# A change to a kernel

A Trainium2 kernel in Tile. Each change is traced through the code before it is run; then its result is given, and at the end why.

## The inputs

From the reference program:

~~~python
D_MODEL = 1024
BATCH = 1
SEQ = 256
DEPTH = 2
GRID_W = 64
CTX_LEN = 256
D_CONV = D_MODEL // 4
CONV_K = 3
D_GMLP = D_MODEL // 4
GMLP_GROUPS = 4
GMLP_CHUNK = 128
HEAD_DIM = 64
N_HEADS = D_MODEL // 128
N_KV_HEADS = N_HEADS // 4
Q_PER_KV = N_HEADS // N_KV_HEADS
WINDOW = 128
ATT_BLOCK = 128
ROPE_BASE = 10000.0
N_BRANCH = 3
D_FF_DENSE = ((8 * D_MODEL // 3) + 255) // 256 * 256
N_EXPERTS = 8
TOP_K = 2
D_FF_EXPERT = 7 * D_MODEL // 2
N_DENSE = (DEPTH + 1) // 2
N_MOE = DEPTH // 2
EPS = 1e-6
NEG_INF = -1e30
OFF_CONV = 0
OFF_GMLP = OFF_CONV + 3 * D_CONV
OFF_Q = OFF_GMLP + 2 * D_GMLP
OFF_K = OFF_Q + N_HEADS * HEAD_DIM
OFF_V = OFF_K + N_KV_HEADS * HEAD_DIM
OFF_GATE = OFF_V + N_KV_HEADS * HEAD_DIM
D_IN = OFF_GATE + N_BRANCH * D_MODEL
KV_W = N_KV_HEADS * HEAD_DIM
kernel_name = "hybrid_parallel_conv_gmlp_swa_moe_dit"
_drawn_inputs = setup_inputs
def setup_inputs(seed: int = 0) -> dict:
    key = jax.random.key(seed)
    ks = jax.random.split(key, 24)
    f32 = jnp.float32
    def nrm(k, shape, scale):
        return jax.random.normal(k, shape, f32) * scale
    D = D_MODEL
    return {
        "x": nrm(ks[0], (BATCH, SEQ, D), 1.0),
        "c": nrm(ks[1], (BATCH, D), 1.0),
        "ctx": nrm(ks[2], (BATCH, CTX_LEN, D), 1.0),
        "c_ctx": nrm(ks[3], (D,), 1.0),
        "w_mod": nrm(ks[4], (DEPTH, D, 6 * D), 0.5 * D ** -0.5),
        "b_mod": nrm(ks[5], (DEPTH, 6 * D), 0.01),
        "norm1_g": 1.0 + nrm(ks[6], (DEPTH, D), 0.05),
        "norm2_g": 1.0 + nrm(ks[7], (DEPTH, D), 0.05),
        "w_in": nrm(ks[8], (DEPTH, D, D_IN), D ** -0.5),
        "conv_w": nrm(ks[9], (DEPTH, CONV_K, D_CONV), CONV_K ** -0.5),
        "gmlp_ws": nrm(ks[10], (DEPTH, GMLP_GROUPS, GMLP_CHUNK, GMLP_CHUNK), GMLP_CHUNK ** -0.5),
        "gmlp_b": 1.0 + nrm(ks[11], (DEPTH, GMLP_GROUPS, GMLP_CHUNK), 0.05),
        "attn_sink": nrm(ks[12], (DEPTH, N_HEADS), 0.5),
        "w_br_conv": nrm(ks[13], (DEPTH, D_CONV, D), D_CONV ** -0.5),
        "w_br_gmlp": nrm(ks[14], (DEPTH, D_GMLP, D), D_GMLP ** -0.5),
        "w_br_attn": nrm(ks[15], (DEPTH, N_HEADS * HEAD_DIM, D), (N_HEADS * HEAD_DIM) ** -0.5),
        "w_out": nrm(ks[16], (DEPTH, D, D), D ** -0.5),
        "ffn_w_gu": nrm(ks[17], (N_DENSE, D, 2 * D_FF_DENSE), D ** -0.5),
        "ffn_w_d": nrm(ks[18], (N_DENSE, D_FF_DENSE, D), D_FF_DENSE ** -0.5),
        "moe_router": nrm(ks[19], (N_MOE, D, N_EXPERTS), D ** -0.5),
        "moe_w_gu": nrm(ks[20], (N_MOE, N_EXPERTS, D, 2 * D_FF_EXPERT), D ** -0.5),
        "moe_w_d": nrm(ks[21], (N_MOE, N_EXPERTS, D_FF_EXPERT, D), D_FF_EXPERT ** -0.5),
        "final_norm_g": 1.0 + nrm(ks[22], (D,), 0.05),
    }
def setup_inputs(seed=0):
    import zlib
    import numpy as np
    out = dict(_drawn_inputs(seed))
    spreads = {}
    factors = {'ctx': 11.53, 'gmlp_b': 4.459, 'attn_sink': 50.546}
    for name, (base, spread) in spreads.items():
        noise = np.random.default_rng([zlib.crc32(name.encode()), seed]).standard_normal(out[name].shape)
        drawn = base * np.exp(spread * noise) if base else spread * noise
        out[name] = __import__('jax').numpy.asarray(drawn.astype(out[name].dtype))
    for name, factor in factors.items():
        out[name] = (out[name] * factor).astype(out[name].dtype)
    return out
~~~

## The kernel

This version passes the check below. Parts that the changes do not touch are left out, as marked.

~~~python
import math
from contextlib import ExitStack
import numpy as np
import concourse.bass as bass
import concourse.tile as tile
from concourse import mybir
# ... lines 7 to 12 stand in the diff
OP = mybir.AluOpType
D = 1024
KD = 8
NT = 512
NX = 256
HD = 64
# ... lines 19 to 21 left out
NE = 8
FE = 3584
NS = FE // 512
SLOTS = 192
EPS = 1e-6
# ... lines 27 to 39 left out
CN_W = _o
# ... lines 41 to 44 left out
class Stream:
# ... lines 46 to 49 left out
        self.lead = 1
        self.held = []
    def add_raw(self, pool, tags):
        self.raw_slots += [(pool, t) for t in tags]
    def add_pairs(self, pool, tags):
        self.pair_slots += [(pool, t + "h", t + "l") for t in tags]
    def dma(self):
        while self.n_dma < len(self.chunks) and self.raw_slots:
            c = self.chunks[self.n_dma]
            c.slot = pool, tag = self.raw_slots.pop(0)
            c.raw = pool.tile([128, 2048], F32, name=tag)
            self.nc.sync.dma_start(c.raw[:, :c.cols], c.ap)
            self.n_dma += 1
# ... lines 63 to 77 left out
    def take(self, n=1):
        self.pair_slots += [c.pair for c in self.held]
        self.conv(self.n_take + n)
        got = self.chunks[self.n_take:self.n_take + n]
        self.held = list(got)
        self.n_take += n
        self.conv(self.n_take + self.lead)
        return got if n > 1 else got[0]
    def free(self, c):
        self.held.remove(c)
        self.pair_slots.append(c.pair)
        self.conv(self.n_take + self.lead)
@with_exitstack
def backbone_kernel(ctx, tc, xT, crow, small, const, moe_const, gmw, gmb, modk, modd, wa, wg2, wg4, wo, fgu, fd, mgu, mdn, fing, out):
    nc = tc.nc
    ctx.enter_context(tc.manual_schedule())
    glob = ctx.enter_context(tc.tile_pool(name="glob", bufs=1))
    layer_stack = ExitStack()
    body = layer_stack.enter_context(tc.tile_pool(name="body", bufs=1, side="right"))
    ps = layer_stack.enter_context(tc.tile_pool(name="ps", bufs=1, space=bass.MemoryType.PSUM))
    def psum(tag):
# ... lines 99 to 105 stand in the diff
    x = body.tile([128, KD, NT], F32, name="x")
    Hh = body.tile([128, KD, NT], F32R, name="Hh")
    Hl = body.tile([128, KD, NT], F32R, name="Hl")
    modv = glob.tile([128, 2, 2, 48], F32, name="modv")
    mcol = glob.tile([128, 2, 2, 48], F32, name="mcol")
    sq_acc = body.tile([128, NT], F32, name="sq_acc")
    ident = idn
    rot = cst[:, CN["rot"][0]:CN["rot"][1]]
    cos = cst[:, CN["cos"][0]:CN["cos"][1]]
    sin = cst[:, CN["sin"][0]:CN["sin"][1]]
    mask = cst[:, CN["mask"][0]:CN["mask"][1]].rearrange("p (i k) -> p i k", i=2)
    sv = {n: sml[:, a:b] for n, (a, b) in SM.items()}
# ... lines 118 to 135 left out
    mraw = {}
    def mod_load(i):
        if i < len(mod_order):
            l, j = mod_order[i]
            mraw[i] = rawp.tile([128, 2048], F32, name="mraw")
            nc.sync.dma_start(mraw[i], modd[l * 24 + j])
    def mod_piece(n, ts, last):
        l, j = mod_order[n]
        w = mraw[n].rearrange("p (t k) -> p t k", t=2)
        for t in ts:
            for v in range(2 if (l == 0 or j < 8) else 1):
                i = 2 * j + t
                for h in range(2):
                    o = (modv if h else mcol)[:, l, v, i:i + 1]
                    nc.vector.tensor_tensor_reduce(scr(), w[:, t, h * 512:(h + 1) * 512], crows[:, v, h * 512:(h + 1) * 512],
                                                   scale=1.0, scalar=mcol[:, l, v, i:i + 1] if h else 0.0,
# ... lines 152 to 163 left out
        for _ in range(min(n, len(background))):
# ... lines 165 to 168 left out
    def mod_add(l, a, b, nv):
        bm = sv["bmod"].rearrange("p (l i) -> p l i", l=2)
        for v in range(nv):
            nc.vector.tensor_tensor(modv[:, l, v, a * 8:b * 8], modv[:, l, v, a * 8:b * 8], bm[:, l, a * 8:b * 8], op=OP.add)
    def mod_scale(l, i, gname, nv):
        g = sv[gname].rearrange("p (l i) -> p l i", l=2)
        for v in range(nv):
            m = modv[:, l, v, i * 8:(i + 1) * 8]
            nc.vector.scalar_tensor_tensor(m, m, 1.0, g[:, l, :], op0=OP.add, op1=OP.mult)
# ... lines 178 to 180 left out
            nc.vector.tensor_scalar(m, m, 0.5, None, op0=OP.mult)
    def mcolumn(l, v, i, k):
        return modv[:, l, v, i * 8 + k:i * 8 + k + 1]
    st = Stream(nc, chunks)
    rawp = ctx.enter_context(tc.tile_pool(name="rawp", bufs=1))
    st.add_raw(rawp, ("raw0", "raw1"))
# ... lines 187 to 193 stand in the diff
        return glob.tile([128, n], dt, name="tiny", bufs=24)
    def rsqrt(nv, n):
        y, t = tiny(), tiny()
        nc.vector.tensor_scalar(y[:, :n].bitcast(I32), nv.bitcast(I32), -0.5, MAGIC, op0=OP.mult, op1=OP.add)
        for _ in range(3):
            nc.vector.tensor_tensor(t[:, :n], y[:, :n], y[:, :n], op=OP.mult)
            nc.vector.tensor_tensor(t[:, :n], t[:, :n], nv, op=OP.mult)
            nc.vector.scalar_tensor_tensor(y[:, :n], t[:, :n], 1.5, y[:, :n], op0=OP.add, op1=OP.mult)
        return y
    nc.sync.dma_start(sml, small)
    nc.sync.dma_start(idn, const[:, 0:128])
    nc.vector.memset(ones, 1.0)
    mk_stack = ExitStack()
    mkp = mk_stack.enter_context(tc.tile_pool(name="mkp", bufs=1))
    mkt = []
    def load_mk(j):
        mkt.append(mkp.tile([128, 2048], F32, name="mk", bufs=5))
        nc.sync.dma_start(mkt[j], modk[j])
    def square(k, n):
        s = scr()
        dst = sq_acc[:, :n] if k == 0 else s[:, :n]
# ... lines 215 to 218 left out
    def silu(dst, src, t):
        nc.scalar.activation(t, src, AF.Tanh, scale=0.5)
        nc.vector.scalar_tensor_tensor(t, t, 1.0, src, op0=OP.add, op1=OP.mult)
        nc.vector.tensor_scalar(dst, t, 0.5, None, op0=OP.mult)
# ... lines 223 to 232 left out
    for b in range(4):
        pr = psum("mm")
        for j in range(2):
            w = mkt[2 * b + j].rearrange("p (k n) -> p k n", k=4)
            for k in range(4):
                mm(pr[0:2, :], cTv[:, 4 * j + k, :], w[:, k, :], start=(j == 0 and k == 0), stop=(j == 1 and k == 3))
            if 2 * b + j < 3:
# ... lines 240 to 246 stand in the diff
            nc.tensor.transpose(pt[:, 2 * i:2 * i + 2], srow[:, i * 128:(i + 1) * 128], idn[0:2, 0:2])
        ptv = pt[:, 0:8].rearrange("p (i v) -> p i v", v=2)
        o = (8 + 4 * b) % 16
        for v in range(2):
            nc.vector.tensor_copy(modv[:, 0, v, o:o + 4], ptv[:, :, v])
        if b == 0:
            for k in range(KD):
                square(k, NT)
        if b == 1:
# ... lines 256 to 262 stand in the diff
    mod_load(0)
    def crows_silu():
        for h in range(4):
            cr = crows.rearrange("p v k -> p (v k)")[:, h * 512:(h + 1) * 512]
            silu(cr, cr, scr())
    def norm(l, n, ish, isc, h32=None):
        nt = n // 128
        ss = psum("pv")
        for i in range(nt):
            mm(ss[:, i:i + 1], sq_acc[:, i * 128:(i + 1) * 128], ones[:, 0:1], start=True, stop=True)
        v = tiny()
        nc.vector.tensor_scalar(v[:, :nt], ss[:, :nt], -0.5 / D, -0.5 * EPS, op0=OP.mult, op1=OP.add)
        r = rsqrt(v[:, :nt], nt)
        rb = psum("pv")
        for i in range(nt):
            mm(rb[:, i * 128:(i + 1) * 128], r[:, i:i + 1].to_broadcast([128, 128]), ident, start=True, stop=True)
        if ish is None:
            return rb
        ts, hs = {}, {}
# ... lines 282 to 304 left out
    def mixer(l):
        n = NT if l == 0 else NX
        nv = 2 if l == 0 else 1
        ns = n // NX
        rate = 1 if l == 0 else 0
        mix_stack = ExitStack()
        mp = mix_stack.enter_context(tc.tile_pool(name=f"mix{l}", bufs=1))
        mix = mp.tile([128, KD, n], F32, name="mix")
        q = {}
        yh, yl = {}, {}
# ... lines 315 to 323 left out
        def tick(cnt=1):
# ... lines 325 to 328 left out
        def block(c, col, width, nn, acts=None):
# ... lines 330 to 356 left out
        for j in range(2):
            c = st.take()
            for i in range(2):
# ... lines 360 to 363 left out
                if j == 0 and i == 0:
# ... lines 365 to 371 left out
                    pt = psum("tp")
# ... lines 373 to 379 left out
        def att_q(j):
# ... lines 381 to 384 left out
            src = q[t][:, s * NX:(s + 1) * NX]
# ... lines 386 to 404 left out
        def att_b(j):
# ... lines 406 to 408 left out
            mx, nm, den, es = tiny(), tiny(), tiny(), tiny()
            if s == 0:
                p = [scr(), scr()]
                for i in range(2):
                    nc.vector.tensor_tensor_reduce(p[i], u["s"][i], mask[:, i, :], scale=0.125, scalar=-1e30, op0=OP.add, op1=OP.max,
                                                   accum_out=mx[:, i:i + 1])
# ... lines 415 to 418 left out
            else:
# ... lines 420 to 424 left out
                for i in range(2):
                    nc.scalar.activation(p[:, i * NX:(i + 1) * NX], sc[:, i, :], AF.Exp, bias=nm[:, i:i + 1], scale=0.125,
                                         accum_out=den[:, i:i + 1])
# ... lines 428 to 434 left out
        def att_c(j):
# ... lines 436 to 439 left out
            for g in range(nk // 2):
                pt = psum("tp")
# ... lines 442 to 451 left out
        def att_d(j):
# ... lines 453 to 458 left out
            if t not in yh:
                yh[t] = mp.tile([128, n], F32R, name="q", bufs=5)
                yl[t] = mp.tile([128, n], F32R, name="yl", bufs=4)
# ... lines 462 to 480 left out
        for g in range(ns):
            pg = psum("mm")
            for i in range(2):
                o = pg[:, i * NX:(i + 1) * NX]
                ts = slice((2 * g + i) * 128, (2 * g + i + 1) * 128)
# ... lines 486 to 495 left out
            for i in range(2):
                bs = tiny()
# ... lines 498 to 527 left out
        def gate_pass(kb, ah, al, first, ticks):
            for d in range(KD):
# ... lines 530 to 535 left out
                tg = scr()
# ... lines 537 to 539 left out
                if first:
                    nc.vector.scalar_tensor_tensor(mix[:, d, :], tg[:, :n], 1.0, pb[:, :n], op0=OP.add, op1=OP.mult)
                else:
                    nc.vector.scalar_tensor_tensor(tg[:, :n], tg[:, :n], 1.0, pb[:, :n], op0=OP.add, op1=OP.mult)
                    nc.vector.tensor_tensor(mix[:, d, :], mix[:, d, :], tg[:, :n], op=OP.add)
                tick(ticks)
        gate_pass(2, lambda k: ygh[:, k, :], lambda k: ygl[:, k, :], True, 1)
        ych, ycl = [mp.tile([128, 2, n], F32R, name=nm) for nm in ("ybh", "ybl")]
        zt = []
        c = st.take()
        cc = []
        for i in range(2):
            p = block(c, i * 128, 128, n)
            t = scr()
            nc.scalar.copy(t[:, :n], p[:, :n])
            cc.append(t)
            tick()
        c = st.take()
        cw = sv["convw"].rearrange("p (l i j) -> p l i j", l=2, i=2)
# ... lines 559 to 565 stand in the diff
                                    p[:, :n].rearrange("p (s t) -> p s t", t=NX), op=OP.mult)
            t = cc[i][:, :n].rearrange("p (s t) -> p s t", t=NX)
            nc.vector.tensor_scalar(t, z[:, :ns, 0:NX], cw[:, l, i, 0:1], None, op0=OP.mult)
            for jj in range(1, 3):
                nc.vector.scalar_tensor_tensor(t, z[:, :ns, jj:jj + NX], cw[:, l, i, jj:jj + 1], t, op0=OP.mult, op1=OP.add)
            tick()
        c = st.take()
        for i in range(2):
# ... lines 574 to 576 left out
            nc.scalar.copy(ych[:, i, :], t)
            nc.vector.tensor_tensor(ycl[:, i, :], t, ych[:, i, :].bitcast(F32), op=OP.subtract)
            tick()
        gate_pass(2, lambda k: ych[:, k, :], lambda k: ycl[:, k, :], False, 1)
        while fill:
            tick()
        gate_pass(4, lambda k: yh[k][:, :], lambda k: yl[k][:, :], False, 0)
# ... lines 584 to 619 left out
    for hf in range(2):
        ah, al = {}, {}
        for f in range(11):
# ... lines 623 to 640 left out
            nc.scalar.copy(ah[f], t)
            nc.vector.tensor_tensor(al[f], t, ah[f].bitcast(F32), op=OP.subtract)
# ... lines 643 to 647 left out
        for d in range(8):
            c = st.take()
# ... lines 650 to 652 left out
            for s in range(2):
                xs = x[:, d, s * NX:(s + 1) * NX]
                nc.vector.scalar_tensor_tensor(xs, p[:, s * NX:(s + 1) * NX], mcolumn(0, s, 5, d), xs, op0=OP.mult, op1=OP.add)
            if hf == 1:
                square(d, NT)
            if hf == 0 or d < 5:
# ... lines 659 to 664 stand in the diff
    mod_scale(1, 4, "n2g", 1)
    mod_half(1, 2, 1)
    mod_half(1, 5, 1)
# ... lines 668 to 678 stand in the diff
    for k in range(KD):
        mm(pl[0:8, :NX], rt[:, k, :], h32[:, k, :], start=k == 0, stop=k == KD - 1)
    lt = scr()
    nc.scalar.copy(lt[0:8, :NX], pl[0:8, :NX])
    plt = psum("tp")
    for i in range(2):
        nc.tensor.transpose(plt[:, i * 8:i * 8 + 8], lt[0:8, i * 128:(i + 1) * 128], ident[0:8, 0:8])
    lg = mo.tile([128, 16], F32, name="lg")
    nc.vector.tensor_copy(lg, plt[:, 0:16])
    tmh = mo.tile([128, 2, D], F32R, name="tmh")
    tml = mo.tile([128, 2, D], F32R, name="tml")
    for i in range(2):
        for g in range(2):
            p = psum("sc")
            for k in range(4):
                nc.tensor.transpose(p[:, k * 128:(k + 1) * 128], h32[:, 4 * g + k, i * 128:(i + 1) * 128], ident)
            nc.scalar.copy(tmh[:, i, g * 512:(g + 1) * 512], p)
            nc.vector.tensor_tensor(tml[:, i, g * 512:(g + 1) * 512], p, tmh[:, i, g * 512:(g + 1) * 512].bitcast(F32), op=OP.subtract)
    sel = mo.tile([128, 2, 8], F32, name="sel")
    gates = mo.tile([128, 2, 8], F32, name="gates")
    for i in range(2):
# ... lines 700 to 704 left out
        nc.vector.tensor_scalar(sel[:, i, :], slots[:, 0:8], fi[:, 0:1], None, op0=OP.is_equal)
        nc.vector.tensor_scalar(oh, slots[:, 0:8], fi[:, 1:2], None, op0=OP.is_equal)
        nc.vector.tensor_tensor(w[:, 0:1], v8[:, 1:2], v8[:, 0:1], op=OP.subtract)
        nc.scalar.activation(w[:, 1:2], w[:, 0:1], AF.Exp)
        nc.vector.tensor_scalar(w[:, 2:3], w[:, 1:2], 1.0, None, op0=OP.add)
# ... lines 710 to 712 left out
        nc.vector.scalar_tensor_tensor(gates[:, i, :], oh, w[:, 4:5], gates[:, i, :], op0=OP.mult, op1=OP.add)
        nc.vector.tensor_tensor(sel[:, i, :], sel[:, i, :], oh, op=OP.add)
    prk = psum("tp")
    mm(prk[:, 0:8], ltri, sel[:, 0, :], start=True, stop=True)
    mm(prk[:, 8:16], ltri, sel[:, 1, :], start=True, stop=False)
    mm(prk[:, 8:16], ones, sel[:, 0, :], start=False, stop=True)
    mm(prk[:, 16:24], ones, sel[:, 0, :], start=True, stop=False)
    mm(prk[:, 16:24], ones, sel[:, 1, :], start=False, stop=True)
# ... lines 721 to 731 stand in the diff
            p = psum("sc")
            for k in range(4):
                nc.tensor.transpose(p[:, k * 128:(k + 1) * 128], x[:, 4 * g + k, i * 128:(i + 1) * 128], ident)
            nc.scalar.copy(xt[:, i, g * 512:(g + 1) * 512], p)
    g2r = mo.tile([128, D], F32, name="g2r")
    for g in range(2):
        p = psum("mm")
        for k in range(4):
            mm(p[:, k * 128:(k + 1) * 128], mcolumn(1, 0, 5, 4 * g + k).to_broadcast([128, 128]), ident, start=True, stop=True)
# ... lines 741 to 756 stand in the diff
    post, items, pieces = [], [], []
    def run_post():
        while post:
            post.pop(0)()
    def item(bank):
        f = items.pop(0) if items else None
        if f is not None:
            f(bank)
    def piece():
        if pieces:
            pieces.pop(0)()
# ... lines 768 to 774 stand in the diff
        for h, tm in enumerate((tmh, tml)):
            for i in range(2):
                mm(bank[:, h * NX:(h + 1) * NX], tm[:, i, d * 128:(d + 1) * 128], P[:, i, h * 128:h * 128 + NX], start=i == 0, stop=i == 1)
        o = X[e]["x"][:, d].rearrange("p (h t) -> p h t", h=2)
        b = bass.AP(tensor=bank.tensor, offset=bank.offset, ap=[list(bank.ap[0]), [320, 2], [1, SLOTS]])
        if d % 2:
            post.append(lambda: nc.scalar.copy(o, b))
        else:
            post.append(lambda: nc.vector.tensor_copy(o, b))
    def prep_g(e, bank):
        P = X[e]["P"].bitcast(F32)
        for s in range(2):
            for i in range(2):
                mm(bank[:, s:s + 1], P[:, i, s * 128:(s + 1) * 128], gates[:, i, e:e + 1], start=i == 0, stop=i == 1)
        X[e]["g"] = gs = mp.tile([128, 2], F32, name="gs", bufs=2)
        post.append(lambda: nc.vector.tensor_copy(gs, bank[:, 0:2]))
    def prep_t(e, bank):
        P = X[e]["P"].bitcast(F32)
        for s in range(2):
            for i in range(2):
                nc.tensor.transpose(bank[:, s * NX + i * 128:s * NX + (i + 1) * 128], P[:, i, s * 128:(s + 1) * 128], ident)
# ... lines 796 to 828 stand in the diff
    for d in range(KD):
        prep_x(0, d, (PU, PT)[d % 2])
        if d % 2:
            run_post()
    prep_g(0, PU)
    prep_t(0, PT)
# ... lines 835 to 878 stand in the diff
                xh, xl = xe[:, kk, 0:128], xe[:, kk, 256:384]
# ... lines 880 to 976 stand in the diff
            nc.vector.tensor_scalar(P[:, i, :], slots[:, 0:64], float(SLOTS), rank[:, i, e:e + 1], op0=OP.add, op1=OP.is_equal)
        xs = mp.tile([128, KD, 64], F32, name="Xe", bufs=2)
        for d in range(KD):
            for n, (tm, i) in enumerate((tm, i) for tm in (tmh, tml) for i in range(2)):
                mm(PO[:, 0:64], tm[:, i, d * 128:(d + 1) * 128].bitcast(F32), P[:, i, :], start=n == 0, stop=n == 3)
            nc.vector.tensor_copy(xs[:, d, :], PO[:, 0:64])
        for i in range(2):
            mm(PO[0:64, 0:1], P[:, i, :], gates[:, i, e:e + 1], start=i == 0, stop=i == 1)
        gs = mp.tile([128, 2], F32, name="gs", bufs=2)
# ... lines 986 to 992 stand in the diff
            nc.sync.dma_start(w, src)
            return w.rearrange("p (a c) -> p a c", c=512)
        for s in range(NS):
            for g, p in enumerate((PG, PU)):
                for j in range(2):
# ... lines 998 to 1000 left out
            tg = moe_scr("tg", 1)
            nc.scalar.activation(tg[0:64], PG[0:64], AF.Tanh, scale=0.5)
            nc.vector.scalar_tensor_tensor(tg[0:64], tg[0:64], 1.0, PG[0:64], op0=OP.add, op1=OP.mult)
            nc.vector.tensor_tensor(tg[0:64], tg[0:64], PU[0:64], op=OP.mult)
            for k in range(4):
                nc.tensor.transpose(PT[:, k * 64:(k + 1) * 64], tg[0:64, k * 128:(k + 1) * 128], ident[0:64, 0:64])
            h = mp.tile([128, 4, 64], F32, name="hs")
            nc.vector.tensor_copy(h.rearrange("p a b -> p (a b)"), PT[:, 0:256])
            for j in range(2):
                w = load(mdn[e, s, j])
# ... lines 1011 to 1039 stand in the diff
    rot = np.zeros((128, 128), f)
    for b in range(0, 128, 32):
        for i in range(16):
            rot[b + 16 + i, b + i] = -1.0
            rot[b + i, b + 16 + i] = 1.0
    row = np.repeat(np.arange(4), 64).astype(f)
    col = np.tile(np.arange(64), 4).astype(f)
    inv = (f(1.0) / np.power(f(10000.0), np.arange(0, 32, 2, dtype=f) / f(32))).astype(f)
    ar, ac = row[:, None] * inv[None, :], col[:, None] * inv[None, :]
    ang = np.concatenate([ar, ar, ac, ac], axis=-1)
    cos = np.cos(ang).astype(f).T
    sin = np.sin(ang).astype(f).T
    qi, kj = np.arange(NX)[:, None], np.arange(NX)[None, :]
    band = np.where(np.abs(qi - kj) <= 128, f(0.0), f(-1e30)).astype(f)
    mask = np.zeros((128, 2, NT), f)
# ... lines 1055 to 1063 stand in the diff
    def kmaj(w, width):
        K, N = w.shape
        return w.reshape(K // 128, 128, N // width, width).transpose(2, 1, 0, 3).reshape(N // width, 128, K // 128 * width)
    def cols(v):
        return v.reshape(-1, 128).T
    d = {}
    X = np.concatenate([i["x"][0], i["ctx"][0]], axis=0)
    d["xT"] = A(X.T.reshape(8, 128, 512).transpose(1, 0, 2).reshape(128, 4096))
    d["crow"] = A(np.concatenate([i["c"], i["c_ctx"][None, :]], axis=0))
    cT = np.stack([cols(i["c"][0]), cols(i["c_ctx"])], axis=-1).reshape(128, 16)
    cw = i["conv_w"].transpose(0, 2, 1).reshape(2, 2, 128, 3).transpose(2, 0, 1, 3).reshape(128, 12)
    sink = np.broadcast_to(i["attn_sink"].reshape(1, 16), (128, 16))
    router = i["moe_router"][0].reshape(8, 128, 8).transpose(1, 0, 2).reshape(128, 64)
    d["small"] = A(np.concatenate([cT, cols(i["norm1_g"].reshape(-1)), cols(i["norm2_g"].reshape(-1)), cols(i["b_mod"].reshape(-1)),
                                   cw, sink, router], axis=1))
    d["const"], d["moe_const"] = shape_constants()
# ... lines 1080 to 1111 left out
def kernel(**inputs):
# ... lines 1113 to 1117 left out
    for name in _INS:
        a = lay[name]
        arrays[f"in_{name}_dram"] = a
        args.append(nc.dram_tensor(f"in_{name}_dram", a.shape, mybir.dt.from_np(a.dtype), kind="ExternalInput").ap())
    args.append(nc.dram_tensor("out_0_dram", (NX, D), F32, kind="ExternalOutput").ap())
# ... lines 1123 to 1126 left out
~~~

## The check

Each version is built for the chip and then run in the instruction-level simulator with its race detector on. The run must end, and the outputs must be finite and agree with the reference within bounds. A version can fail by a data race, a semaphore race, a deadlock, NaN or inf, wrong values, a read of memory that it has not written, or a refusal by the build. The simulator fills memory that was never written with NaN and refuses most reads of bytes that still belong to an earlier tile. Tile gives a tile its slot at its first write; tiles of one tag take their slots in the order in which the code first writes them, while other ready work may be reordered; a deadlock over slots is found when the kernel is built.

## Change 1, to the kernel above

~~~diff
--- before.py
+++ after.py
@@ -7,6 +7,7 @@
 from concourse._compat import with_exitstack
 F32 = mybir.dt.float32
 F32R = mybir.dt.float32r
+BF16 = mybir.dt.bfloat16
 I32 = mybir.dt.int32
 U32 = mybir.dt.uint32
 AF = mybir.ActivationFunctionType
@@ -99,7 +100,7 @@
         bufs = {"mm": 3, "sc": 2, "tp": 2, "pv": 1}[tag]
         return ps.tile([128, 512], F32, name=tag, bufs=bufs)
     mm = nc.tensor.matmul
-    cst = body.tile([128, CN_W], F32, name="cst")
+    cst = body.tile([128, KD * NX], F32, name="cst")
     idn = glob.tile([128, 128], F32, name="idn")
     sml = glob.tile([128, SM_W], F32, name="sml")
     ones = glob.tile([128, 128], F32, name="ones")
@@ -187,7 +188,8 @@
     st.add_pairs(rawp, ("w0", "w1"))
     front_stack = ExitStack()
     front = front_stack.enter_context(tc.tile_pool(name="front", bufs=1, side="right"))
-    crows = front.tile([128, 2, D], F32, name="crows")
+    crow_stack = ExitStack()
+    crows = crow_stack.enter_context(tc.tile_pool(name="crows", bufs=1, side="right")).tile([128, 2, D], F32, name="crows")
     def scr(dt=F32):
         return front.tile([128, 512], dt, name="scr", bufs=10)
     def tiny(n=8, dt=F32):
@@ -240,7 +242,7 @@
                 load_mk(5 + 2 * b + j)
             if 2 * b + j in (1, 2):
                 st.dma()
-        srow = front.tile([2, 512], F32, name="srow", bufs=2)
+        srow = mkp.tile([2, 512], F32, name="srow", bufs=2)
         nc.scalar.copy(srow, pr[0:2, :])
         pt = psum("tp")
         for i in range(4):
@@ -256,7 +258,7 @@
             mod_add(0, 1, 2, 2)
             mod_scale(0, 1, "n1g", 2)
             st.conv(1)
-    nc.sync.dma_start(cst, const[:, 128:])
+    nc.sync.dma_start(cst[:, :CN_W], const[:, 128:])
     nc.sync.dma_start(crows, bass.AP(tensor=crow.tensor, offset=crow.offset, ap=[[0, 128], [1, 2 * D]]))
     mk_stack.close()
     mod_add(0, 0, 1, 2)
@@ -559,7 +561,7 @@
         L = NX + 2
         for i in range(2):
             p = block(c, i * 128, 128, n)
-            z = mp.tile([128, 2, L], F32, name="z", bufs=2)
+            z = mp.tile([128, ns, L], F32, name="z", bufs=2)
             nc.vector.memset(z[:, :ns, 0:1], 0.0)
             nc.vector.memset(z[:, :ns, L - 1:L], 0.0)
             nc.vector.tensor_tensor(z[:, :ns, 1:1 + NX], cc[i][:, :n].rearrange("p (s t) -> p s t", t=NX),
@@ -659,6 +661,13 @@
                 bg(1)
     ffn_stack.close()
     bg_until(1000)
+    crow_stack.close()
+    pre = ctx.enter_context(tc.tile_pool(name="pre", bufs=1))
+    st.add_raw(rawp, ("mraw",))
+    st.add_raw(pre, ("raw2", "raw3"))
+    st.add_pairs(pre, ("w2",))
+    st.lead = 2
+    st.dma()
     mod_add(1, 0, 2, 2)
     mod_add(1, 2, 6, 1)
     mod_scale(1, 1, "n1g", 2)
@@ -668,11 +677,10 @@
     norm(1, NT, 0, 1)
     mixer(1)
     mo = ctx.enter_context(tc.tile_pool(name="moe", bufs=1))
-    mst = mo.tile([128, 512], F32, name="mst")
+    mst = mo.tile([128, 256], F32, name="mst")
     nc.sync.dma_start(mst, moe_const)
-    ltri, slots = mst[:, 0:128], mst[:, 128:512]
-    h_stack = ExitStack()
-    h32 = h_stack.enter_context(tc.tile_pool(name="hp", bufs=1, side="right")).tile([128, KD, NX], F32, name="h32")
+    ltri, slots = mst[:, 0:128], mst[:, 128:256]
+    h32 = cst.rearrange("p (k t) -> p k t", k=KD)
     norm(1, NX, 3, 4, h32=h32)
     rt = sv["router"].rearrange("p (k e) -> p k e", k=8)
     pl = psum("mm")
@@ -721,11 +729,22 @@
     rank = mo.tile([128, 2, 8], F32, name="rank")
     nc.vector.tensor_scalar(rank, sel, -4096.0, 4096.0, op0=OP.mult, op1=OP.add)
     nc.vector.tensor_tensor(rank, rank, prk[:, 0:16].rearrange("p (i e) -> p i e", i=2), op=OP.add)
-    cnt = mo.tile([128, 9], I32, name="cnt")
-    most = tiny()
+    cnt = mo.tile([128, 25], I32, name="cnt")
+    most, full, half = tiny(), tiny(), tiny()
     nc.vector.tensor_copy(cnt[:, 0:8], prk[:, 16:24])
+    nc.vector.tensor_scalar(full, prk[:, 16:24], 64.0, None, op0=OP.is_gt)
+    nc.vector.tensor_scalar(half, prk[:, 16:24], 128.0, None, op0=OP.is_gt)
+    nc.vector.tensor_tensor(half, half, full, op=OP.subtract)
+    nc.vector.tensor_scalar(half, half, 1.0, None, op0=OP.add)
+    nc.vector.tensor_copy(cnt[:, 8:16], full)
+    nc.vector.tensor_copy(cnt[:, 16:24], half)
     nc.vector.tensor_reduce(most[:, 0:1], prk[:, 16:24], axis=mybir.AxisListType.X, op=OP.max)
-    nc.vector.tensor_copy(cnt[:, 8:9], most[:, 0:1])
+    nc.vector.tensor_copy(cnt[:, 24:25], most[:, 0:1])
+    rank_h = mo.tile([128, 2, 8], F32, name="rank_h")
+    for i in range(2):
+        nc.vector.scalar_tensor_tensor(rank_h[:, i, :], full, -128.0, rank[:, i, :], op0=OP.mult, op1=OP.add)
+    none = mo.tile([128, 8], BF16, name="none")
+    nc.vector.memset(none, 0.0)
     xt = mo.tile([128, 2, D], F32, name="xt")
     for i in range(2):
         for g in range(2):
@@ -741,16 +760,12 @@
         nc.scalar.copy(g2r[:, g * 512:(g + 1) * 512], p)
     acc = mo.tile([128, 2, D], F32, name="acc")
     nc.gpsimd.memset(acc, 0.0)
-    h_stack.close()
     front_stack.close()
     layer_stack.close()
     mp = ctx.enter_context(tc.tile_pool(name="moe2", bufs=1, side="right", reuse_waits="tile"))
     pm = ctx.enter_context(tc.tile_pool(name="pm", bufs=1, space=bass.MemoryType.PSUM, reuse_waits="tile"))
-    st.add_raw(rawp, ("mraw",))
-    st.add_raw(mp, ("rx", "ry"))
-    st.add_pairs(mp, ("v0", "v1"))
+    st.add_pairs(mp, ("w3",))
     st.lead = 4
-    st.dma()
     PG, PU, PO, PT = [pm.tile([128, 512], F32, name=nm) for nm in ("PG", "PU", "PO", "PT")]
     PY, PYO = [pm.tile([128, 2, 512], F32, name=nm) for nm in ("PY", "PYO")]
     X = {}
@@ -768,7 +783,10 @@
     def prep_p(e, bank=None):
         P = mp.tile([128, 2, 384], F32R, name="P")
         for i in range(2):
-            nc.vector.tensor_scalar(P[:, i, :], slots, rank[:, i, e:e + 1], None, op0=OP.is_equal)
+            wide = P[:, i, :].rearrange("p (a b) -> p a b", b=128)[:, 0:3:2, :]
+            nc.vector.tensor_scalar(wide, slots[:, None, :].to_broadcast([128, 2, 128]), rank[:, i, e:e + 1], None, op0=OP.is_equal)
+            side = P[:, i, 128:256].rearrange("p (a b) -> p a b", a=2)
+            nc.vector.tensor_scalar(side, slots[:, None, 0:64].to_broadcast([128, 2, 64]), rank_h[:, i, e:e + 1], None, op0=OP.is_equal)
         X[e] = dict(P=P, x=mp.tile([128, KD, 2 * SLOTS], F32R, name="Xe", bufs=2))
     def prep_x(e, d, bank):
         P = X[e]["P"]
@@ -796,33 +814,62 @@
         X[e]["T"] = pt = mp.tile([128, 2, NX], F32R, name="Pt", bufs=2)
         post.append(lambda: nc.scalar.copy(pt.rearrange("p a b -> p (a b)"), bank))
     def scale_y(e):
-        def go(nm, p, gs):
+        def go(nm, p, gs, cond):
             X[e][nm] = yh, yl = [mp.tile([128, D], F32R, name=nm + h) for h in "hl"]
-            def work():
-                src = p.rearrange("p a b -> p (a b)")
+            src = p.rearrange("p a b -> p (a b)")
+            with tc.If(cond > 0):
                 nc.scalar.mul(yh, src, gs)
                 nc.vector.scalar_tensor_tensor(yl, src, gs, yh.bitcast(F32), op0=OP.mult, op1=OP.subtract)
-            return work
         gs = X[e]["g"]
-        go("Y", PY, gs[:, 0:1])()
-        work = go("YO", PYO, gs[:, 1:2])
-        with tc.If(over[e] > 128):
-            work()
-    def scatter(e, i, g, bank):
+        go("Y", PY, gs[:, 0:1], full_[e])
+        go("YO", PYO, gs[:, 1:2], half_[e])
+    def scale_last():
+        e = NE - 1
+        gs = X[e]["g"]
+        ts = [moe_scr("to"), moe_scr("to")]
+        for nm, p, j, cond in (("Y", PY, 0, full_[e]), ("YO", PYO, 1, half_[e])):
+            X[e][nm] = yh, yl = [mp.tile([128, D], F32R, name=nm + h) for h in "hl"]
+            with tc.If(cond > 0):
+                for b in range(2):
+                    bs = slice(b * 512, (b + 1) * 512)
+                    nc.vector.scalar_tensor_tensor(ts[b], p[:, b, :], gs[:, j:j + 1], g2r[:, bs], op0=OP.mult, op1=OP.mult)
+                    nc.scalar.copy(yh[:, bs], ts[b])
+                for b in range(2):
+                    bs = slice(b * 512, (b + 1) * 512)
+                    nc.vector.tensor_tensor(yl[:, bs], ts[b], yh[:, bs].bitcast(F32), op=OP.subtract)
+    def residual(i, g):
+        a, r = (v[:, i, g * 512:(g + 1) * 512] for v in (acc, xt))
+        nc.gpsimd.tensor_tensor(a, a, g2r[:, g * 512:(g + 1) * 512], op=OP.mult)
+        nc.vector.tensor_tensor(r, r, a, op=OP.add)
+    def scatter(e, i, g, bank, dst=None):
         pt = X[e]["T"]
         ts, gs = slice(i * 128, (i + 1) * 128), slice(g * 512, (g + 1) * 512)
         def go(first, s, nm, last):
             for n, y in enumerate(X[e][nm]):
                 mm(bank, pt[:, s, ts], y[:, gs], start=first and n == 0, stop=last and n == 1)
-        with tc.If(over[e] > 128) as c:
-            go(True, 1, "YO", False)
-            go(False, 0, "Y", True)
+        with tc.If(full_[e] > 0) as c:
+            with tc.If(half_[e] > 0) as c2:
+                go(True, 1, "YO", False)
+                go(False, 0, "Y", True)
+            with c2.Else():
+                go(True, 0, "Y", True)
         with c.Else():
-            go(True, 0, "Y", True)
-        a = acc[:, i, gs]
+            go(True, 1, "YO", True)
+        a = (acc if dst is None else dst)[:, i, gs]
         post.append(lambda: nc.vector.tensor_tensor(a, a, bank, op=OP.add))
     def idle(bank):
-        mm(bank[:, 0:8], ident, ones[:, 0:8], start=True, stop=True)
+        mm(bank[0:8, 0:8], none, none, start=True, stop=True)
+    def modes(e, full, both, half, bank=None):
+        with tc.If(full_[e] > 0) as c:
+            full()
+            if both is not None:
+                with tc.If(half_[e] > 0) as c2:
+                    both()
+                if bank is not None:
+                    with c2.Else():
+                        idle(bank)
+        with c.Else():
+            half()
     def moe_scr(nm, bufs=2):
         return mp.tile([128, 512], F32, name=nm, bufs=bufs)
     prep_p(0)
@@ -835,44 +882,41 @@
     def turn(src):
         for k in range(4):
             nc.tensor.transpose(PT[:, k * 128:(k + 1) * 128], src[:, k * 128:(k + 1) * 128], ident)
-    def turn_o(src):
+    def turn_o(src, bank):
         for k in range(4):
-            nc.tensor.transpose(PT[:, k * 64:(k + 1) * 64], src[0:64, k * 128:(k + 1) * 128], ident[0:64, 0:64])
-    def turned():
-        hh, hl = [mp.tile([128, 4, 128], F32R, name=nm) for nm in ("hh", "hl")]
-        nc.scalar.copy(hh.rearrange("p a b -> p (a b)"), PT)
-        nc.vector.tensor_tensor(hl.rearrange("p a b -> p (a b)"), PT, hh.rearrange("p a b -> p (a b)").bitcast(F32), op=OP.subtract)
-        return hh, hl
-    def turned_o(e):
-        hs = mp.tile([128, 4, 128], F32R, name="hs")
-        p = PT[:, 0:256].rearrange("p (a b) -> p a b", a=4)
-        with tc.If(over[e] > 128):
+            nc.tensor.transpose(bank[:, k * 64:(k + 1) * 64], src[0:64, k * 128:(k + 1) * 128], ident[0:64, 0:64])
+    def turned(e):
+        hh, hl, hs = [mp.tile([128, 4, 128], F32R, name=nm) for nm in ("hh", "hl", "hs")]
+        def full():
+            nc.scalar.copy(hh.rearrange("p a b -> p (a b)"), PT)
+            nc.vector.tensor_tensor(hl.rearrange("p a b -> p (a b)"), PT, hh.rearrange("p a b -> p (a b)").bitcast(F32), op=OP.subtract)
+        def half(bank):
+            p = bank[:, 0:256].rearrange("p (a b) -> p a b", a=4)
             nc.scalar.copy(hs[:, :, 0:64], p)
             nc.vector.tensor_tensor(hs[:, :, 64:128], p, hs[:, :, 0:64].bitcast(F32), op=OP.subtract)
-        return hs
-    def two_chunks(go, go_o, over, none, bank, more=None, then=None):
+        modes(e, full, None, lambda: half(PT))
+        return hh, hl, hs, half
+    def two_chunks(e, go, go_o, dst, dst_o, bank, more=None, then=None):
         cs = st.take(2)
         run_post()
         piece()
-        go(0, cs[0])
-        with tc.If(over > 128) as c:
-            for j in range(2):
-                go_o(j, cs[j])
-            if more is not None:
-                more()
-        with c.Else():
-            idle(none)
-        if then is not None:
-            then()
-        st.free(cs[0])
-        run_post()
-        go(1, cs[1])
+        for j in range(2):
+            def both():
+                go_o(j, cs[j], dst_o)
+                if j == 0 and more is not None:
+                    more()
+            modes(e, lambda: go(j, cs[j], dst), both, lambda: go_o(j, cs[j], dst), dst_o)
+            if j == 0:
+                if then is not None:
+                    then()
+                st.free(cs[0])
+                run_post()
         item(bank)
     def expert_products(e, p, more=None, then=None):
         xe = X[e]["x"]
         def views(c):
             return [a.rearrange("p (k c) -> p k c", k=4) for a in (c.hi, c.lo)]
-        def go(j, c):
+        def go(j, c, p):
             h, l = views(c)
             for k in range(4):
                 kk = 4 * j + k
@@ -880,97 +924,97 @@
                 mm(p, xh, h[:, k, :], start=kk == 0, stop=False)
                 mm(p, xl, h[:, k, :], start=False, stop=False)
                 mm(p, xh, l[:, k, :], start=False, stop=kk == 7)
-        def go_o(j, c):
+        def go_o(j, c, p):
             for k in range(4):
                 kk = 4 * j + k
                 for n, w in enumerate(views(c)):
-                    mm(PO, xe[:, kk, 128:256], w[:, k, :], start=kk == 0 and n == 0, stop=kk == 7 and n == 1)
-        two_chunks(go, go_o, over[e], PO, PT, more, then)
-    def down(e, s, main, rest):
+                    mm(p, xe[:, kk, 128:256], w[:, k, :], start=kk == 0 and n == 0, stop=kk == 7 and n == 1)
+        two_chunks(e, go, go_o, p, PO, PT, more, then)
+    def down(e, s, h3):
+        hh, hl, hs, _ = h3
         def views(c):
             return [a.rearrange("p (f b c) -> p f b c", f=2, b=2) for a in (c.hi, c.lo)]
-        def go(j, c):
-            hh, hl = main
+        def go(j, c, p):
             h, l = views(c)
             for f in range(2):
                 ff = 2 * j + f
                 for b in range(2):
-                    mm(PY[:, b, :], hh[:, ff, :], h[:, f, b, :], start=s == 0 and ff == 0, stop=False)
-                    mm(PY[:, b, :], hl[:, ff, :], h[:, f, b, :], start=False, stop=False)
-                    mm(PY[:, b, :], hh[:, ff, :], l[:, f, b, :], start=False, stop=s == NS - 1 and ff == 3)
-        def go_o(j, c):
+                    mm(p[:, b, :], hh[:, ff, :], h[:, f, b, :], start=s == 0 and ff == 0, stop=False)
+                    mm(p[:, b, :], hh[:, ff, :], l[:, f, b, :], start=False, stop=False)
+                    mm(p[:, b, :], hl[:, ff, :], h[:, f, b, :], start=False, stop=s == NS - 1 and ff == 3)
+        def go_o(j, c, p):
             for f in range(2):
                 ff = 2 * j + f
                 for n, w in enumerate(views(c)):
                     for b in range(2):
-                        mm(PYO[:, b, :], rest[:, ff, :], w[:, f, b, :], start=s == 0 and ff == 0 and n == 0, stop=s == NS - 1 and ff == 3 and n == 1)
-        two_chunks(go, go_o, over[e], PYO[:, 0], PU)
-    def whole(dst):
-        nc.scalar.copy(dst[0:64], PO[64:128])
-        nc.vector.tensor_tensor(dst[0:64], dst[0:64], PO[0:64], op=OP.add)
+                        mm(PYO[:, b, :], hs[:, ff, :], w[:, f, b, :], start=s == 0 and ff == 0 and n == 0, stop=s == NS - 1 and ff == 3 and n == 1)
+        two_chunks(e, go, go_o, PY, PYO[:, 0], PU)
+    def whole(dst, p):
+        nc.scalar.copy(dst[0:64], p[64:128])
+        nc.vector.tensor_tensor(dst[0:64], dst[0:64], p[0:64], op=OP.add)
     engines = [mybir.EngineType.PE, mybir.EngineType.DVE, mybir.EngineType.Activation, mybir.EngineType.SP]
     def load_count(e, n):
         return nc.values_load(cnt[0:1, e:e + 1], engines=engines[:n], min_val=0, max_val=NX, skip_runtime_bounds_check_because="only compared")
-    over = []
+    full_, half_ = [], []
+    most_ = load_count(24, 4)
     t = None
     for n in range(NE * NS + 1):
         e, s = divmod(n, NS)
         d, ds = divmod(n - 1, NS)
         if s == 0 and e < NE:
-            over.append(load_count(e, 3))
+            full_.append(load_count(8 + e, 3))
+            half_.append(load_count(16 + e, 3))
             items += [None] * 4
             if e > 0:
                 items += [lambda bank, e=e, i=i, g=g: scatter(e - 1, i, g, bank) for i in range(2) for g in range(2)]
             else:
                 items += [None] * 4
-            if e + 1 < NE:
+            if e + 1 == NE:
+                items += [None] * 3 + [lambda bank, i=i, g=g: residual(i, g) for i in range(2) for g in range(2)]
+            else:
                 items += [None, lambda bank, e=e: prep_p(e + 1)]
                 items += [lambda bank, e=e, k=k: prep_x(e + 1, k, bank) for k in range(KD)]
                 items += [lambda bank, e=e: prep_g(e + 1, bank), lambda bank, e=e: prep_t(e + 1, bank)]
                 items += [None]
         got = {}
         if n > 0:
-            turn(t[0])
-            post.append(lambda: got.setdefault("m", turned()))
+            modes(d, lambda: turn(t[0]), None, lambda: turn_o(t[1], PT))
+            post.append(lambda: got.setdefault("h", turned(d)))
         def more():
-            turn_o(t[1])
+            turn_o(t[1], PG)
         def rest():
-            got.setdefault("o", turned_o(d))
+            if s == 0 or e == NE:
+                modes(d, lambda: None, more, lambda: idle(PT), PT)
+            modes(d, lambda: None, lambda: got["h"][3](PG), lambda: None)
         if e < NE:
             expert_products(e, PG)
             tg, to, uo = moe_scr("tg", 1), moe_scr("to"), moe_scr("uo", 1)
-            nc.scalar.activation(tg, PG, AF.Tanh, scale=0.5)
-            nc.vector.scalar_tensor_tensor(tg, tg, 1.0, PG, op0=OP.add, op1=OP.mult)
-            with tc.If(over[e] > 128):
-                whole(uo)
-                nc.scalar.activation(to[0:64], uo[0:64], AF.Tanh, scale=0.5)
-                nc.vector.scalar_tensor_tensor(to[0:64], to[0:64], 1.0, uo[0:64], op0=OP.add, op1=OP.mult)
-        if n > 0 and s == 0:
-            run_post()
-            with tc.If(over[d] > 128) as c:
-                more()
-            with c.Else():
-                idle(PT)
-            post.append(rest)
+            def full():
+                nc.scalar.activation(tg, PG, AF.Tanh, scale=0.5)
+                nc.vector.scalar_tensor_tensor(tg, tg, 1.0, PG, op0=OP.add, op1=OP.mult)
+            modes(e, full, lambda: whole(uo, PO), lambda: whole(uo, PG))
+            def gate():
+                with tc.If(half_[e] > 0):
+                    nc.scalar.activation(to[0:64], uo[0:64], AF.Tanh, scale=0.5)
+                    nc.vector.scalar_tensor_tensor(to[0:64], to[0:64], 1.0, uo[0:64], op0=OP.add, op1=OP.mult)
+            post.append(gate)
         if e < NE:
-            expert_products(e, PU, more if s else None, rest if s else None)
-            nc.vector.tensor_tensor(tg, tg, PU, op=OP.mult)
-            with tc.If(over[e] > 128):
-                whole(uo)
+            expert_products(e, PU, more if s else None, rest if n else None)
+            def last(u):
+                whole(uo, u)
                 nc.vector.tensor_tensor(to[0:64], to[0:64], uo[0:64], op=OP.mult)
+            modes(e, lambda: nc.vector.tensor_tensor(tg, tg, PU, op=OP.mult), lambda: last(PO), lambda: last(PU))
         else:
             run_post()
+            rest()
         if n > 0:
-            down(d, ds, got["m"], got["o"])
-            if ds == NS - 1:
+            down(d, ds, got["h"])
+            if ds == NS - 1 and e < NE:
                 pieces.append(lambda d=d: scale_y(d))
         t = (tg, to)
-    while pieces:
-        piece()
-    for i in range(2):
-        for g in range(2):
-            scatter(NE - 1, i, g, (PU, PT, PG, PO)[2 * i + g])
-    run_post()
+    finr = rawp.tile([128, 2048], F32, name="raw1")[:, :D]
+    nc.sync.dma_start(finr, bass.AP(tensor=fing.tensor, offset=fing.offset, ap=[[0, 128], [1, D]]))
+    scale_last()
     def spill(e):
         P = mp.tile([128, 2, 64], F32, name="P")
         for i in range(2):
@@ -986,7 +1030,7 @@
         nc.vector.tensor_copy(gs[0:64, 0:1], PO[0:64, 0:1])
         for i in range(2):
             nc.tensor.transpose(PT[0:64, i * 128:(i + 1) * 128], P[:, i, :], ident)
-        pt = mp.tile([128, NX], F32, name="Pt", bufs=2)
+        pt = mp.tile([128, NX], F32, name="Xe", bufs=2)
         nc.vector.tensor_copy(pt[0:64, :], PT[0:64, :NX])
         def load(src):
             w = rawp.tile([128, 2048], F32, name="raw0")
@@ -1011,29 +1055,42 @@
                 for f in range(2):
                     for b in range(2):
                         mm(PY[0:64, b, :], h[:, 2 * j + f, :], w[:, 2 * f + b, :], start=s == 0 and j == 0 and f == 0, stop=s == NS - 1 and j == 1 and f == 1)
-        y = mp.tile([128, D], F32, name="Yl")
-        nc.vector.tensor_scalar(y[0:64], PY[0:64].rearrange("p a b -> p (a b)"), gs[0:64, 0:1], None, op0=OP.mult)
+        y = [moe_scr(nm, 1) for nm in ("tg", "uo")]
+        for g in range(2):
+            nc.vector.tensor_scalar(y[g][0:64], PY[0:64, g, :], gs[0:64, 0:1], None, op0=OP.mult)
         for i in range(2):
             for g in range(2):
-                mm(PO, pt[0:64, i * 128:(i + 1) * 128], y[0:64, g * 512:(g + 1) * 512], start=True, stop=True)
-                a = acc[:, i, g * 512:(g + 1) * 512]
-                nc.vector.tensor_tensor(a, a, PO, op=OP.add)
-    with tc.If(load_count(NE, 4) > SLOTS):
+                mm(PO, pt[0:64, i * 128:(i + 1) * 128], y[g][0:64], start=True, stop=True)
+                r = xt[:, i, g * 512:(g + 1) * 512]
+                t = moe_scr("to")
+                nc.vector.tensor_tensor(t, g2r[:, g * 512:(g + 1) * 512], PO, op=OP.mult)
+                nc.vector.tensor_tensor(r, r, t, op=OP.add)
+    with tc.If(most_ > SLOTS):
         for e in range(NE):
             with tc.If(load_count(e, 4) > SLOTS):
                 spill(e)
-    finr = mp.tile([128, D], F32, name="Yh")
-    nc.sync.dma_start(finr, bass.AP(tensor=fing.tensor, offset=fing.offset, ap=[[0, 128], [1, D]]))
+    for g in range(2):
+        for i in range(2):
+            scatter(NE - 1, i, g, (PU, PT, PG, PO)[2 * i + g], xt)
+        run_post()
+    ss = tiny()
+    for g in range(2):
+        for i in range(2):
+            nc.scalar.activation(acc[:, i, g * 512:(g + 1) * 512], xt[:, i, g * 512:(g + 1) * 512], AF.Square, accum_out=ss[:, 2 * g + i:2 * g + i + 1])
+    v = tiny()
+    nc.vector.tensor_tensor(v[:, 0:2], ss[:, 0:2], ss[:, 2:4], op=OP.add)
+    nc.vector.tensor_scalar(v[:, 0:2], v[:, 0:2], -0.5 / D, -0.5 * EPS, op0=OP.mult, op1=OP.add)
+    r = rsqrt(v[:, 0:2], 2)
     for i in range(2):
-        xi, ai = xt[:, i, :], acc[:, i, :]
-        nc.vector.tensor_tensor(ai, ai, g2r, op=OP.mult)
-        nc.vector.tensor_tensor(xi, xi, ai, op=OP.add)
-        ss = tiny()
-        nc.scalar.activation(ai, xi, AF.Square, accum_out=ss[:, 0:1])
-        nc.vector.tensor_scalar(ss[:, 1:2], ss[:, 0:1], -0.5 / D, -0.5 * EPS, op0=OP.mult, op1=OP.add)
-        r = rsqrt(ss[:, 1:2], 1)
-        nc.vector.scalar_tensor_tensor(ai, xi, r[:, 0:1], finr, op0=OP.mult, op1=OP.mult)
-        nc.sync.dma_start(out[i * 128:(i + 1) * 128, :], ai)
+        for g in range(2):
+            cs = slice(g * 512, (g + 1) * 512)
+            o = acc[:, i, cs]
+            if i and g:
+                nc.gpsimd.tensor_scalar(o, xt[:, i, cs], r[:, i:i + 1], None, op0=OP.mult)
+                nc.gpsimd.tensor_tensor(o, o, finr[:, cs], op=OP.mult)
+            else:
+                nc.vector.scalar_tensor_tensor(o, xt[:, i, cs], r[:, i:i + 1], finr[:, cs], op0=OP.mult, op1=OP.mult)
+            nc.sync.dma_start(out[i * 128:(i + 1) * 128, cs], o)
 def shape_constants():
     f = np.float32
     ident = np.eye(128, dtype=f)
@@ -1055,9 +1112,7 @@
     mask[:, :, :NX] = band.reshape(2, 128, NX).transpose(1, 0, 2)
     const = np.concatenate([ident, rot, np.concatenate([cos, cos], 0), np.concatenate([sin, sin], 0), mask.reshape(128, -1)], axis=1)
     ltri = np.triu(np.ones((128, 128), f), 1)
-    slots = np.arange(SLOTS, dtype=f)
-    slots = np.concatenate([slots, slots[128:], slots[:128]])
-    moe = np.concatenate([ltri, np.broadcast_to(slots[None, :], (128, 384))], axis=1)
+    moe = np.concatenate([ltri, np.broadcast_to(np.arange(128, dtype=f)[None, :], (128, 128))], axis=1)
     return np.ascontiguousarray(const), np.ascontiguousarray(moe)
 def layouts(i):
     A = np.ascontiguousarray
~~~

### Trace

1. Hunks in order.
- `BF16` added.
- `cst` grows to `[128, 2048]` f32 in `body`; its DMA fills `cst[:, :CN_W]`.
- `crows` moves to its own right-side pool, closed after `bg_until`.
- `srow` moves to `mkp`.
- `z` becomes `[128, ns, L]`.
- New pool `pre` with `raw2`, `raw3`, pair `w2`; `mraw` joins the stream before layer 1; `lead = 2`.
- `mst` 256 wide; `h32` aliases `cst`.
- `cnt` 25 wide; new `full`, `half`, `rank_h`, `none`.
- `moe2` stream slots: `rx`, `ry`, `v0`, `v1` out, `w3` in.
- `prep_p` builds `P` in three blocks.
- `scale_y`, `scale_last`, `residual`, `scatter`, `idle`, `modes`: three modes per expert.
- `turn_o`, `half` in `turned`, `two_chunks`, `go`, `go_o`, `whole` take a bank; PG receives transposes.
- Main loop rewritten; `finr` in tag `raw1`.
- `spill`: `pt` in tag `Xe`, `y` in `tg`/`uo`, adds into `xt`.
- Final norm by halves, one half on GpSimd.
- Host `slots` is 0..127.

2. `cst`: CN_W = rot 128 + cos 256 + sin 256 + mask 2×512 = 1664, below 2048. `h32` is written by `norm(1, NX, 3, 4, h32=h32)` after `mixer(1)`, the last printed reader of `rot`, `cos`, `sin`, `mask`. It is the same tile, so the write is tracked after those reads. Columns 1664..2047 are read only as `h32`. The lines in `norm` that write it are left out.

3. Pools. Right side: body, front, crows; closed as crows, front, body. `srow` is read by the transposes before `mk_stack.close()`. `z[:, :ns]` matches the new shape. During `mixer(1)` SBUF gains `pre`: 8 + 8 KiB raw plus the pair, 16 KiB if each half is 2048 f32r. It loses `crows` (8 KiB), and `mix` is 8 KiB instead of 16. The left-out allocations prevent a total.

4. Modes. `full` = count > 64. `half` = (count > 128) − full + 1. Count ≤ 64 gives full 0, half 1; 65..128 gives 1, 0; above 128 gives 1, 1. 512 routings over 8 experts average 64, so the half-only mode is likely to execute. `P` columns 0:128 and 256:384 compare 0..127 with `rank`; columns 128:256 compare 0..63 twice with `rank − 128·full`. `prep_x` h=0 copies bank columns 0:192 (hi main, hi side); h=1 copies from 320, which is `P` column 128+64 = 192: lo side, then lo main. So `xe` 128:256 is hi side then lo side, and 256:384 lo main, as `go` and `go_o` read. Unselected ranks of 4096 minus 128 match nothing.

5. PT, n > 0. `modes(d, turn(t[0]), None, turn_o(t[1], PT))` writes PT in either mode. `turned(d)` runs at the first `run_post` of `expert_products(e, PG)`, reading PT whole (full) or 0:256 (half). The next call that can write PT is `item(PT)` after that or, for e == NE, the `idle(PT)` in `rest`. `tg` and `to` of trip n−1 were written under the same condition of expert d that now reads them.

6. PG and PO, half-only: `go_o(j, cs[j], dst)` writes PG over kk 0..7 with `start` at kk 0; `whole(uo, PG)` folds partitions 64:128 onto 0:64; `gate` writes `to`; `last(PU)` reuses `uo` afterwards. Both mode: j=0 `go_o` starts PO, j=1 closes it, with no `idle(PO)` in between since that sits in the Else. Full-only: `idle` writes PO[0:8, 0:8] from bf16 zeros, an fp32 PSUM output, and nothing reads it.

7. `more` writes PG during the PU products, after the tanh and `whole` reads of PG in program order; `rest` evacuates it into `hs` via `got["h"][3](PG)`. Can `turn_o(t[1], PG)` read a released `to`? `to` has two slots: trip n−1's tile is live while trip n's `gate` writes the other. At s == 0 the condition must be expert d's, and `rest` supplies it with `modes(d, lambda: None, more, ...)`. Its `idle(PT)` falls after `turned` read PT and, for e < NE, before the `item(PT)` of the PU products. That call and the next build an If body or Else with no instruction (`lambda: None`); the Trainium skill does not say whether the build accepts that.

8. `down` in half-only mode. `go_o(j, c, p)` ignores `p` and writes PYO, which `scale_y` reads under `half_`. In full-only mode `idle(PYO[:, 0])` uses `start=True` on a PYO bank. The Trainium skill, "PSUM — Partial Sum Buffer", states that a first matmul clears the bank's written-bits over its quadrants and warns that an open group would lose its sum. No PYO group is open for a full-only expert, and the next half expert starts at `s == 0 and ff == 0 and n == 0`. Does that idle clobber unread data of expert d−1? `scale_y(d-1)` runs at the first `piece()` of trip s=1, before `down(d, 0)`.

9. Values of PYO. Rows 0:64 are hi·W, rows 64:128 lo·W; `gs[:, 1]` comes from `P` columns 128:256, both copies, and `pt[:, 1]` sums both in `scatter`. Half-only: `go(True, 1, "YO", True)` starts and stops its own group; `Y`, unwritten in that mode, is not read.

10. Item counts. Three items per trip. For e=1: trip n=7 takes 3 Nones; n=8 runs `scale_y(0)` at its first `piece()`, then None, scatter, scatter. For e=7: 21 items in trips 49..55 plus one in trip 56. List: 4 None, 4 scatters (4..7), 3 None, residuals 11..14. The last scatter's `acc` add is posted at index 7 and runs at the next `run_post`, before residual. For e<7: 4+4+2+8+2+1 = 21, exact. Scatter banks: index 4 is PT in trip n=8 after the PU products, when `turned` has read PT; its add runs in `down`'s `run_post`.

11. Tail. `scale_last` takes two `to` tiles with bufs 2; the tile `to` of trip 55 was last read at n=56 before `down`. `ts[b]` are written inside If blocks, both slots free by then. The product includes `g2r`, so `scatter(..., xt)` adds the gated value; `residual` had folded `acc·g2r` into `xt`. Each VectorE op has at most one PSUM input. `spill` uses rank ≥ 192, where full = half = 1 covers 0..191. `pt` in tag `Xe` shares two slots with `xs`; X[7]["x"] is dead after trip 55, and X[7]["T"] keeps its `Pt` slot for the final scatter.

12. `finr` takes tag `raw1`, one slot. The stream's last raw chunk must be converted first, and all chunks are taken by n=56; the conversion lines are left out. With `lead = 4` and four pairs (w0..w3), two held, `conv` can run only as far as free pairs allow; its guard is left out. Before the change the count was also four (w0, w1, v0, v1), so the same guard applies to the same count.

13. Final norm. `ss` columns 2g+i: columns 0:2 are g=0, 2:4 are g=1, summed per i. `acc` is scratch after `residual`. GpSimd touches SBUF only, two ops on the same partitions of one tracked tile. `full` and `half` are `tiny` tiles consumed at once, within 24 slots.

14. Weighing. No printed line gives a certain fault. Open risks are at build time: SBUF room for `pre` during `mixer(1)`, empty and nested If bodies, and tiles written only inside branches holding one-slot tags. The riskiest new access is `turn_o(t[1], PG)` into PG, closed by the earlier tanh and `whole` reads on the same tile and by `got["h"][3](PG)` in `rest` before the next `start`. The forecast is a pass, with moderate confidence.

Verdict before the run: it passes the check (chance of passing: 62 in 100).

### Result

The version passed the check.

## Why change 1 passed

A near version deadlocked:

~~~text
DeadlockException: Deadlock detected!
Tile Pt_24939 (needed by I-24881, BassTileConditionalBlock from kernel.py::1067) is waiting for a slot of tag 'Pt' (without tag= or offset=, a tile's tag is its name) of pool 'moe2' (bufs=2); only 1 of that tag's slots is held (by Pt_22775), but this control-flow block can't start until as many are free as its body uses.
If the tiles on a line above must be live at the same time, raise bufs= for their tag or give some of them another tag.
  line 1177, in kernel: with tile.TileContext(nc) as tc:
~~~

From that version to this one:

~~~diff
--- before.py
+++ after.py
@@ -101,5 +101,5 @@
         return ps.tile([128, 512], F32, name=tag, bufs=bufs)
     mm = nc.tensor.matmul
-    cst = body.tile([128, CN_W], F32, name="cst")
+    cst = body.tile([128, KD * NX], F32, name="cst")
     idn = glob.tile([128, 128], F32, name="idn")
     sml = glob.tile([128, SM_W], F32, name="sml")
@@ -259,5 +259,5 @@
             mod_scale(0, 1, "n1g", 2)
             st.conv(1)
-    nc.sync.dma_start(cst, const[:, 128:])
+    nc.sync.dma_start(cst[:, :CN_W], const[:, 128:])
     nc.sync.dma_start(crows, bass.AP(tensor=crow.tensor, offset=crow.offset, ap=[[0, 128], [1, 2 * D]]))
     mk_stack.close()
@@ -681,5 +681,5 @@
     nc.sync.dma_start(mst, moe_const)
     ltri, slots = mst[:, 0:128], mst[:, 128:256]
-    h32 = Hl.bitcast(F32)[:, :, :NX]
+    h32 = cst.rearrange("p (k t) -> p k t", k=KD)
     norm(1, NX, 3, 4, h32=h32)
     rt = sv["router"].rearrange("p (k e) -> p k e", k=8)
@@ -1031,5 +1031,5 @@
         for i in range(2):
             nc.tensor.transpose(PT[0:64, i * 128:(i + 1) * 128], P[:, i, :], ident)
-        pt = mp.tile([128, NX], F32, name="Pt", bufs=2)
+        pt = mp.tile([128, NX], F32, name="Xe", bufs=2)
         nc.vector.tensor_copy(pt[0:64, :], PT[0:64, :NX])
         def load(src):
@@ -1056,9 +1056,10 @@
                     for b in range(2):
                         mm(PY[0:64, b, :], h[:, 2 * j + f, :], w[:, 2 * f + b, :], start=s == 0 and j == 0 and f == 0, stop=s == NS - 1 and j == 1 and f == 1)
-        y = mp.tile([128, D], F32, name="Yl")
-        nc.vector.tensor_scalar(y[0:64], PY[0:64].rearrange("p a b -> p (a b)"), gs[0:64, 0:1], None, op0=OP.mult)
+        y = [moe_scr(nm, 1) for nm in ("tg", "uo")]
+        for g in range(2):
+            nc.vector.tensor_scalar(y[g][0:64], PY[0:64, g, :], gs[0:64, 0:1], None, op0=OP.mult)
         for i in range(2):
             for g in range(2):
-                mm(PO, pt[0:64, i * 128:(i + 1) * 128], y[0:64, g * 512:(g + 1) * 512], start=True, stop=True)
+                mm(PO, pt[0:64, i * 128:(i + 1) * 128], y[g][0:64], start=True, stop=True)
                 r = xt[:, i, g * 512:(g + 1) * 512]
                 t = moe_scr("to")
~~~

The weakest place is the reordered tail. The change moves `scatter(NE - 1, i, g, ..., xt)` from before the block `with tc.If(most_ > SLOTS):` to after it. The last expert's tiles therefore stay live across that block: `X[e]["T"]` holds one of the two `Pt` slots, and `scale_last` holds `Yh`, `Yl`, `YOh`, `YOl`, one slot each.

The rule comes from the message: a control-flow block cannot start until as many slots of a tag are free as the tiles that its body allocates use. The near version kept `name="Pt", bufs=2` in `spill`. The body calls `spill(e)` for eight experts. By the message one slot is held, by Pt_22775, and the block still cannot start, so the body needs both. The only `Pt` tile with readers left at that point is the last expert's `X[e]["T"]`. Its readers are the final scatters, written after the block, so the build found the deadlock. In the kernel before the change the same `Pt` line was safe because that scatter and `run_post()` came before the block.

This version writes `pt = mp.tile([128, NX], F32, name="Xe", bufs=2)`. Both `Xe` slots are free, since the last expert's `x` has no reader after trip 55; `xs` takes one and `pt` the other. `y` moves to `tg` and `uo`, whose tiles are dead by then. Left in `Yl`, it would likely have blocked the same way (not run).

On a chip. No chip run of this version is shown, and a pass in the simulator leaves that open.

The trace in hindsight. Step 11 decided it: `pt` in tag `Xe` beside `xs`, X[7]["x"] dead after trip 55, X[7]["T"] keeping its `Pt` slot for the final scatter. It did not state the rule that a block needs the slots of the tiles that its body allocates free at entry, did not check `y` leaving `Yl`, and step 14 ranked the PG transposes as riskiest instead.

Step 4 is false in "Unselected ranks of 4096 minus 128": an unselected rank is 4096 plus the running count, and `rank_h` takes off 128 only where `full` is 1, so it is at least 3968; the conclusion stands.

Step 10 miscounts. Trip n=0 has no `down` and takes two items, so one None of expert 0's 21 is left over and every later list starts one item late. Trip n=8 takes None, None, scatter; index 4 falls to the `item(PU)` of `down`, not to PT, and its add runs at the first `run_post` of trip n=9. The order of `scale_y`, the scatters and `residual` is unchanged.

Step 7 is false in "That call and the next": every branch of the first `modes` call in `rest` ends in an instruction (`more` or `idle(PT)`); only the second call has an empty Else.

Steps 2, 3 and 12 rested on left-out lines; step 12 also leaned on the unchanged pair count. The result settles SBUF room for `pre`, empty and nested If bodies, and one-slot tiles written in branches.

To carry over. When a change moves the last reader of a tile past a conditional block, list the tags that the block's body allocates and check that each has as many free slots at the block's entry as the body uses.
